# A change to a kernel

A Trainium2 kernel in raw Bass. Each change is traced through the code before it is run; then its result is given, and at the end why.

## The inputs

From the reference program:

~~~python
D_MODEL = 1024
BATCH = 1
SEQ = 256
DEPTH = 2
N_MIXERS = 2
CONV_WIDTH = 3
MLA_HEADS = 8
Q_LORA = 384
KV_LORA = 256
QK_NOPE = 128
QK_ROPE = 64
QK_HEAD = QK_NOPE + QK_ROPE
V_HEAD = 128
ROPE_THETA = 10000.0
ATTN_BLOCK = 128
PEER_HEADS = 8
PEER_KEYS = 128
PEER_EXPERTS = PEER_KEYS * PEER_KEYS
PEER_DKEY = 256
PEER_HALF = PEER_DKEY // 2
PEER_TOPK = 16
PEER_CHUNK = 128
NORM_EPS = 1e-6
kernel_name = "hybrid_shortconv_mla_peer_adaln"
_drawn_inputs = setup_inputs
def setup_inputs(seed: int = 0) -> dict:
    key = jax.random.key(seed)
    ks = jax.random.split(key, 24)
    f32 = jnp.float32
    n_conv = (DEPTH + N_MIXERS - 1) // N_MIXERS
    n_mla = DEPTH // N_MIXERS
    D = D_MODEL
    def nrm(k, shape, std):
        return jax.random.normal(k, shape, f32) * std
    def gain(k, shape):
        return 1.0 + 0.02 * jax.random.normal(k, shape, f32)
    x = jax.random.normal(ks[0], (BATCH, SEQ, D), f32)
    c = jax.random.normal(ks[1], (BATCH, D), f32)
    positions = jnp.broadcast_to(jnp.arange(SEQ, dtype=jnp.int32)[None, :], (BATCH, SEQ))
    return {
        "x": x,
        "c": c,
        "positions": positions,
        "tok_norm": gain(ks[2], (DEPTH, D)),
        "ch_norm": gain(ks[3], (DEPTH, D)),
        "ada_w": nrm(ks[4], (DEPTH, D, 6 * D), 0.5 * D ** -0.5),
        "ada_b": nrm(ks[5], (DEPTH, 6 * D), 0.02),
        "conv_in_w": nrm(ks[6], (n_conv, D, 3 * D), D ** -0.5),
        "conv_w": nrm(ks[7], (n_conv, CONV_WIDTH, D), CONV_WIDTH ** -0.5),
        "conv_out_w": nrm(ks[8], (n_conv, D, D), D ** -0.5),
        "mla_in_w": nrm(ks[9], (n_mla, D, Q_LORA + KV_LORA + QK_ROPE), D ** -0.5),
        "q_a_norm": gain(ks[10], (n_mla, Q_LORA)),
        "kv_a_norm": gain(ks[11], (n_mla, KV_LORA)),
        "q_b_w": nrm(ks[12], (n_mla, Q_LORA, MLA_HEADS * QK_HEAD), Q_LORA ** -0.5),
        "kv_b_w": nrm(ks[13], (n_mla, KV_LORA, MLA_HEADS * (QK_NOPE + V_HEAD)), KV_LORA ** -0.5),
        "q_norm": gain(ks[14], (n_mla, QK_HEAD)),
        "k_norm": gain(ks[15], (n_mla, QK_HEAD)),
        "mla_out_w": nrm(ks[16], (n_mla, MLA_HEADS * V_HEAD, D), (MLA_HEADS * V_HEAD) ** -0.5),
        "peer_q_w": nrm(ks[17], (DEPTH, D, PEER_HEADS * PEER_DKEY), D ** -0.5),
        "peer_subkeys": nrm(ks[18], (DEPTH, PEER_HEADS, 2, PEER_KEYS, PEER_HALF), PEER_HALF ** -0.5),
        "peer_u": nrm(ks[19], (DEPTH, PEER_EXPERTS, D), D ** -0.5),
        "peer_v": nrm(ks[20], (DEPTH, PEER_EXPERTS, D), 0.5),
    }
def setup_inputs(seed=0):
    import zlib
    import numpy as np
    out = dict(_drawn_inputs(seed))
    spreads = {}
    factors = {'tok_norm': 3.017,
     'ch_norm': 19.67,
     'q_a_norm': 8.0,
     'kv_a_norm': 8.0,
     'q_norm': 8.0,
     'k_norm': 8.0}
    for name, (base, spread) in spreads.items():
        noise = np.random.default_rng([zlib.crc32(name.encode()), seed]).standard_normal(out[name].shape)
        drawn = base * np.exp(spread * noise) if base else spread * noise
        out[name] = __import__('jax').numpy.asarray(drawn.astype(out[name].dtype))
    for name, factor in factors.items():
        out[name] = (out[name] * factor).astype(out[name].dtype)
    return out
~~~

## The kernel

This version passes the check below. Parts that the changes do not touch are left out, as marked.

~~~python
from contextlib import ExitStack
import numpy as np
import concourse.bass as bass
from concourse import mybir
F32 = mybir.dt.float32
F32R = mybir.dt.float32r
BF16 = mybir.dt.bfloat16
F16 = mybir.dt.float16
U32 = mybir.dt.uint32
I32 = mybir.dt.int32
ALU = mybir.AluOpType
ACT = mybir.ActivationFunctionType
AX = mybir.AxisListType
P = 128
D = 1024
KB = D // P
T = 256
TT = T // P
HEADS = 8
Q_LORA, KV_LORA, ROPE, NOPE, VH = 384, 256, 64, 128, 128
HALF_ROPE = ROPE // 2
QB, KVB = Q_LORA // P, KV_LORA // P
KEYS, TOPK = 128, 16
PAIRS = 2 * HEADS
SEL = HEADS * TOPK
EPS = 1e-6
QK_HEAD = NOPE + ROPE
RAW = 4
HI, LO = 4, 2
HI_LEAD = HI - 1
ADA = 4
ADA_FIRST = 40
QUART = KEYS // 4
AHEAD = QUART
GT = 16
DUP = 4
STEPS = ((0, 1), (2,), (3, 4), (5,))
QUAD = 4
CANDS = 64
CAND_ROWS = ((0, 0, 1, 16), (16, 1, 3, 8), (40, 4, 4, 4), (56, 8, 8, 1))
G_SCALE = 2.0 ** 14
NEG = -3.0e38
C_ID, C_ONE, C_MASK = 0, 128, 256
C_HEAD = 640
C_GROUP = C_HEAD + 15
C_FIRST = C_GROUP + 12
C_SPREAD = C_FIRST + 8
C_FREQ = C_SPREAD + 2 * P
C_N = C_FREQ + 1
V_TOK, V_CH, V_ADAB, V_CONV, V_QA, V_KVA, V_QN, V_KN = 0, 16, 32, 128, 152, 155, 157, 160
V_N = 164
STAGES = [("conv_in", 24), ("conv_out", 8), ("sel0", 24), ("ahead0", 24), ("mix0", 192), ("last0", 32),
# ... lines 53 to 63 left out
WIDTHS = {BASE["q_b"] + _j: 2 * Q_LORA for _j in range(6)} | {BASE["k_b"] + _j: 2 * KV_LORA for _j in range(4)}
TWO_PI = 2.0 * np.pi
# ... lines 66 to 68 left out
ROUND = 12582912.0
def program(nc, xT_in, c_in, pos_in, vec_in, con_in, ada_in, pan_in, key_in, iota_in, u_in, v_in, out):
    ctx = ExitStack()
    with ctx:
        def sb(name, shape, dt=F32):
            return ctx.enter_context(nc.sbuf_tensor(name, shape, dt))
        def sem(name):
            return ctx.enter_context(nc.semaphore(name))
        xT = sb("xT", [P, KB * T])
        con = sb("con", [P, C_N])
        vec = sb("vec", [P, V_N])
        eps = sb("eps", [P, 1])
        crow = sb("crow", [P, D])
        mod = sb("mod", [P, 96])
        ada_sum = sb("ada_sum", [P, 4])
# ... lines 84 to 90 left out
        arena = sb("arena", [P, 2 * QUART * T])
# ... lines 92 to 105 left out
        warm_to = sb("warm_to", [P, 1])
        act32 = ring_g[:, 0:2048]
        s_sb = ring_g[:, 2048:3200].rearrange("p (e n) -> p e n", e=3)
        pT = ring_g[:, 3200:3968].rearrange("p (e n) -> p e n", e=2)
        cosb = ring_g[:, 3584:3840]
        sinb = ring_g[:, 3840:4096]
        rms = ring_g[:, 4096:4608]
        rstd = ring_g[:, 4608:5120]
        q_sb = ring_g[:, 5120:5632].rearrange("p (e n) -> p e n", e=2)
        ang = ring_g[:, 7296:7552]
        tmp = ring_g[:, 7552:7808]
        posi = ring_g[:, 7808:8064].bitcast(I32)
        ada = arena[:, 10240:10240 + ADA * D].rearrange("p (a d) -> p a d", d=D)
        sq = arena[:, 0:2048]
        c_sb = arena[:, 2048:2048 + T]
        u_pad = arena[:, 2560:2560 + T + 2]
        conv_t = arena[:, 3072:3072 + T]
        sq_sum = arena[:, 3328:3328 + T]
        qn = arena[:, 0:2048]
        qr = arena[:, 2048:3072]
        kn = arena[:, 3072:5120]
        kr = arena[:, 5120:6144]
        vv = arena[:, 6144:8192]
        sqn = arena[:, 8192:10240]
        sqr = arena[:, 10240:11264]
        rotq = arena[:, 8192:9216]
        rot = arena[:, 11264:12288]
        sqk = arena[:, 12288:14336]
        sqkr = arena[:, 14336:14848]
        qz = arena[:, 12288:16384]
        kraw = act32[:, 0:512]
# ... lines 137 to 144 left out
        keyx = arena[:, 12288:12288 + TT * SEL].bitcast(BF16)
        row_f = arena[:, 12544:12544 + TT * SEL]
        col_f = arena[:, 12800:12800 + TT * SEL]
        from_f = arena[:, 13056:13056 + TT * SEL]
        iota_w = arena[:, 5120:5120 + KEYS * GT // 2].bitcast(BF16)
        eq = arena[:, 13312:13312 + SEL * TOPK].bitcast(BF16)
        eab = arena[:, 6144:6144 + TT * 2 * SEL]
        esum = arena[:, 6656:6656 + 16]
        top_i = arena[:, 10240:10752].bitcast(U32).rearrange("p (t n) -> p t n", t=TT)
        best_v = arena[:, 10752:11008].rearrange("p (t n) -> p t n", t=TT)
        best_p = arena[:, 11008:11264].bitcast(U32).rearrange("p (t n) -> p t n", t=TT)
        gate = arena[:, 11264:11520].rearrange("p (t n) -> p t n", t=TT)
        dec_u = arena[:, 11520:12032].bitcast(U32).rearrange("p (x n) -> p x n", x=2)
        keys = arena[:, 8192:8192 + PAIRS * KEYS]
        yrow = arena[:, 0:TT * D]
        ps = [ctx.enter_context(nc.psum_tensor(f"bank{b}", [P, 512], F32)) for b in range(8)]
        PAN = ps[0:2]
        STAT = ps[2]
        SC = ps[3:5]
        TR = ps[5:7]
        OV = ps[7]
        YB = ps[2:6]
        GB = ps[6:8]
        BC = [ps[b] for b in (0, 1, 3, 4, 5, 6)]
        ident = con[:, C_ID:C_ID + P]
        ones = con[:, C_ONE:C_ONE + P]
        s_const = sem("constants_landed")
        s_iota = sem("later_constants_landed")
        s_eps = sem("eps_set")
        s_key = sem("subkeys_landed")
        s_out = sem("output_stored")
        s_pos = sem("positions_landed")
        landed = [sem(f"panel_landed{i}") for i in range(RAW)]
        hi_done = sem("panel_hi_ready")
        lo_done = sem("panel_lo_ready")
        pan_done = sem("panel_multiplied")
        evac = {n: sem(f"evacuated_{n}") for n, _ in STAGES}
        ada_landed = [sem(f"ada_landed{i}") for i in range(ADA)]
        ada_used = sem("ada_rows_used")
        ada1_landed = sem("ada1_landed")
        ada1_used = sem("ada1_used")
        ada_seen = sem("ada_slot_seen_free")
        s_silu = sem("silu_c_ready")
# ... lines 188 to 191 left out
        sq_block = sem("block_squares_ready")
# ... lines 193 to 248 left out
        def ring(stage, j, unroll=0, it=0):
            i = BASE[stage] + j
            step = unroll // RAW * 16
            return i % RAW, i % LO, it * step + 16 * (i // RAW + 1), it * unroll + (i + 1)
        @block.sync
        def _(sp):
            def load(src, index, stage, j, unroll=0, it=0, width=D):
                slot, _, _, n = ring(stage, j, unroll, it)
                sp.wait_ge(lo_done, n)
                sp.dma_start(raw[:, slot, 0:width], src[bass.ds(index, 1), :, 0:width].rearrange("o p n -> p (o n)")
                             ).then_inc(landed[slot], 16)
            def load_panel(stage, j, unroll=0, it=0, width=D):
                load(pan_in, it * unroll + (DENSE[stage] + j), stage, j, unroll, it, width)
            def load_ada(n, row, slot):
                sp.wait_ge(ada_used, n + 1)
                sp.dma_start(ada[:, slot, :], ada_in[bass.ds(row, 1)].rearrange("o p n -> p (o n)")
                             ).then_inc(ada_landed[slot], 16)
            def load_experts(l):
                k0 = KEYS * l
# ... lines 268 to 284 left out
                with sp.Fori(0, 8) as it:
                    for j in range(4):
                        load(v_in, it * 4 + (k0 + 3 * QUART + j), f"last{l}", j, 4, it)
            sp.dma_start(crow[:], c_in.partition_broadcast(P)).then_inc(s_const, 16)
            sp.dma_start(vec[:], vec_in).then_inc(s_const, 16)
            sp.dma_start(xT[:], xT_in).then_inc(s_const, 16)
            sp.dma_start(con[:, 0:C_MASK], con_in[:, 0:C_MASK]).then_inc(s_const, 16)
            for first in (KB, 0):
# ... lines 293 to 327 left out
            sp.wait_ge(x_ready, 4)
            sp.dma_start(out, xT[:]).then_inc(s_out, 16)
            sp.wait_ge(s_out, 16)
        @block.tensor
        def _(pe):
            def product(bank, slots, col0, kb, act0, halves=None):
                for k in range(kb):
                    if halves and k % (KB // 2) == 0:
                        pe.wait_ge(halves[0], halves[1] + 1 + k // (KB // 2))
                    w = slice(col0 + k * P, col0 + (k + 1) * P)
                    a = slice((act0 + k) * T, (act0 + k + 1) * T)
                    pe.matmul(bank, w_hi[:, slots[0], w], act_hi[:, a], start=(k == 0), stop=False)
                    pe.matmul(bank, w_hi[:, slots[0], w], act_lo[:, a], start=False, stop=False)
                    last = pe.matmul(bank, w_lo[:, slots[1], w], act_hi[:, a], start=False, stop=(k == kb - 1))
                return last
            def wait_panel(stage, j, unroll=0, it=0):
                slots = wait_split(stage, j, unroll, it)
                pe.wait_ge(evac[stage], it * unroll + (j + 1))
                return slots
            def full_panel(stage, j, unroll=0, it=0, halves=None):
                slots = wait_panel(stage, j, unroll, it)
                product(PAN[j % 2][:, 0:T], slots, 0, KB, 0, halves).then_inc(pan_done, 1)
            def square_sums(n):
                for t in range(TT):
                    pe.wait_ge(sq_ready, n - 1 + t + 1)
                    for k in range(KB):
                        mm = pe.matmul(STAT[:, t * P:(t + 1) * P], ones, sq[:, t * D + k * P:t * D + (k + 1) * P],
                                       start=(k == 0), stop=(k == KB - 1))
                mm.then_inc(sum_ready, 1)
            def block_square_sum(n):
                pe.wait_ge(sq_summed, n // 2)
                pe.matmul(STAT[:, 0:T], ones, sq_sum, start=True, stop=True).then_inc(sum_ready, 1)
            def wait_split(stage, j, unroll, it):
                slot, lo_slot, _, n = ring(stage, j, unroll, it)
                pe.wait_ge(lo_done, n + RAW)
                return slot, lo_slot
            def u_panel(l, stage, j, unroll, it, nth, bank, halves=None):
                slots = wait_split(stage, j, unroll, it)
                pe.wait_ge(pan_read[l], nth)
                product(bank[:, 0:T], slots, 0, KB, 0, halves).then_inc(pan_done, 1)
            def v_panel(stage, j, unroll, it, par, e):
                slots = wait_split(stage, j, unroll, it)
                for t in range(TT):
                    a = slice(e * T + t * P, e * T + (t + 1) * P)
                    for wt, parts in ((wt_hi, (0, 1)), (wt_lo, (0,))):
                        for v in parts:
                            for n in range(2):
                                mm = pe.matmul(YB[2 * t + n][:], wt[:, par, a], (w_hi, w_lo)[v][:, slots[v], n * 512:(n + 1) * 512],
                                               start=False, stop=False, skip_group_check=True)
                mm.then_inc(pan_done, 1)
            def scatter_side(l, par, count):
                pe.wait_ge(hot_ready, count)
                pe.wait_ge(g_read, count + 1)
                hb = hot_b[:, par, :].rearrange("p (t b) -> p t b", t=GT)
                hg = hot_g[:, par, :].rearrange("p (t a) -> p t a", t=GT)
                for t in range(GT):
                    o = t % (GT // 2) * 2 * QUART
                    mm = pe.matmul(GB[t // (GT // 2)][:, o:o + 2 * QUART], hb[:, t, :], hg[:, t, :], start=True,
                                   stop=True)
                mm.then_inc(g_done, 1)
            def scatter(l, par, count):
                pe.wait_ge(hot_ready, count)
                pe.wait_ge(g_read, count)
                hb = hot_b[:, par, :].rearrange("p (t b) -> p t b", t=GT)
                hg = hot_g[:, par, :].rearrange("p (t x a) -> p t x a", x=2, t=GT)
                for t in range(GT):
                    for x in range(2):
                        mm = pe.matmul(GB[par][:, t * QUART:(t + 1) * QUART], hb[:, t, :], hg[:, t, x, :],
                                       start=(x == 0), stop=(x == 1))
                mm.then_inc(g_done, 1)
# ... lines 398 to 400 left out
                def scores(it, h, p):
                    pe.wait_ge(pan_read[l], it * 12 + (3 * h + p + 3))
                    pe.wait_ge(sc_used, it * 8 + (16 * l + 2 * h + p + 1))
                    for t in range(TT):
                        mm = pe.matmul(SC[p][:, t * P:(t + 1) * P], q_sb[:, p, t * P:(t + 1) * P],
                                       keys[:, bass.ds((it * 8 + (2 * h + p)) * KEYS, KEYS)], start=True, stop=True)
                    mm.then_inc(sc_done, 1)
# ... lines 408 to 458 left out
            def latent_sums(bank, n, k0, blocks):
                pe.wait_ge(lat_sq, n)
                for k in range(blocks):
                    mm = pe.matmul(bank[:, 0:T], ones, sqn[:, (k0 + k) * T:(k0 + k + 1) * T],
                                   start=(k == 0), stop=(k == blocks - 1))
                mm.then_inc(lat_sum, 1)
            def head_sums(bank, n, nope, rope):
                pe.wait_ge(head_sq, n)
                for h in range(HEADS):
                    pe.matmul(bank[0:HEADS, 0:T], con[:, C_HEAD + 7 - h:C_HEAD + 15 - h], nope[:, h * T:(h + 1) * T],
                              start=(h == 0), stop=False)
                for i, (src, c) in enumerate(rope):
                    mm = pe.matmul(bank[0:HEADS, 0:T], con[:, c:c + HEADS], src, start=False,
                                   stop=(i == len(rope) - 1))
                mm.then_inc(head_sum, 1)
            def attention():
# ... lines 475 to 481 left out
                for j in range(6):
                    slots = wait_panel("q_b", j)
                    product(PAN[j % 2][:, 0:T], slots, 0, QB, 0)
                    product(PAN[j % 2][:, T:2 * T], slots, Q_LORA, QB, 0).then_inc(pan_done, 1)
                pe.wait_ge(act_ready, 2)
                for j in range(4):
                    slots = wait_panel("k_b", j)
                    product(PAN[j % 2][:, 0:T], slots, 0, KVB, QB)
                    product(PAN[j % 2][:, T:2 * T], slots, KV_LORA, KVB, QB).then_inc(pan_done, 1)
                head_sums(OV, 1, sqn, [(sqr[:, (2 * x + i) * T:(2 * x + i + 1) * T], C_GROUP + 4 - 4 * i)
                                       for x in range(2) for i in range(2)])
# ... lines 493 to 573 left out
        def _(act):
            def split_hi(stage, j, unroll=0, it=0):
                slot, _, count, n = ring(stage, j, unroll, it)
                width = D if unroll else WIDTHS.get(BASE[stage] + j, D)
                act.wait_ge(landed[slot], count)
                act.wait_ge(pan_done, n)
                nc.scalar.copy(w_hi[:, slot, 0:width], raw[:, slot, 0:width]).then_inc(hi_done, 1)
            def split_act(n, c0, width):
                act.wait_ge(f32_ready, n)
                nc.scalar.copy(act_hi[:, c0:c0 + width], lat[:, c0:c0 + width]).then_inc(act_hi_ready, 1)
            def warm(func):
                nc.scalar.activation(warm_to[:], eps[:], func)
            def squares(t):
                by_block = lambda a, w: a.rearrange("p (k t) -> p k t", t=w)
                nc.scalar.activation(by_block(sq[:, t * D:(t + 1) * D], P), by_block(xT[:], T)[:, :, t * P:(t + 1) * P],
                                     ACT.Square).then_inc(sq_ready, 1)
            def rms_of(n):
                act.wait_ge(sum_ready, n)
                nc.scalar.activation(rms[:, 0:T], STAT[:, 0:T], ACT.Sqrt, bias=eps[:], scale=1.0 / D
                                     ).then_inc(rms_ready, 1)
            def normalise(n, l, s0):
                for half in range(2):
                    act.wait_ge(scaled, 2 * n - 1 + half)
                    for k in range(half * KB // 2, (half + 1) * KB // 2):
                        c = l * 48 + s0 * KB + k
                        i = nc.scalar.activation(act_hi[:, k * T:(k + 1) * T], act32[:, k * T:(k + 1) * T],
                                                 ACT.Identity, bias=mod[:, c:c + 1])
                    i.then_inc(norm_hi, 1)
            def residual_panels(stage):
                warm(ACT.Sqrt)
                for i in range(KB):
                    act.wait_ge(evac[stage], i + 3)
                    c = slice(i * T, (i + 1) * T)
                    nc.scalar.activation(sq[:, c], xT[:, c], ACT.Square).then_inc(sq_block, 1)
                    if i + HI_LEAD < KB:
                        split_hi(stage, i + HI_LEAD)
            def gelu(l, stage, j, unroll, it, bank, slot):
                act.wait_ge(pan_done, ring(stage, j, unroll, it)[3] + HI)
                nc.scalar.activation(ring_g[:, bass.ds(slot * T, T)], bank[:, 0:T], ACT.Gelu).then_inc(pan_read[l], 1)
            def copy_gates(quarter, par, count, token0):
                act.wait_ge(g_done, count + 2)
                g = arena[:, quarter % 2 * QUART * T:(quarter % 2 + 1) * QUART * T].rearrange("p (a t) -> p a t", t=T)
                nc.scalar.copy(g[:, :, bass.ds(token0, GT)], GB[par][:].rearrange("p (t a) -> p a t", a=QUART)
                               ).then_inc(g_read, 1)
            def copy_first(quarter, count, token0):
                act.wait_ge(g_done, count + 2)
                g = arena[:, quarter % 2 * QUART * T:(quarter % 2 + 1) * QUART * T].rearrange("p (a t) -> p a t", t=T)
                for n in range(2):
                    i = nc.scalar.copy(g[:, :, bass.ds(token0 + n * (GT // 2), GT // 2)],
                                       GB[n][:].rearrange("p (t x a) -> p x a t", x=2, a=QUART)[:, 0])
                i.then_inc(g_first, 1)
            def split_weighted(par, count):
                act.wait_ge(w_mul, count)
                nc.scalar.copy(wt_hi[:, par, :], w32[:]).then_inc(wt_hi_ready, 1)
            def peer(l):
                rms_of(2 * l + 2)
# ... lines 630 to 635 left out
                with act.Fori(0, 2) as it:
                    for h in range(4):
                        for j in range(3):
                            i = 3 * h + j
                            split_hi(f"sel{l}", i + HI_LEAD, 12, it)
                            if j < 2:
                                act.wait_ge(pan_done, ring(f"sel{l}", i, 12, it)[3] + HI)
                                nc.scalar.copy(q_sb[:, j, :], PAN[i % 2][:, 0:T]).then_inc(pan_read[l], 1)
                            else:
                                gelu(l, f"sel{l}", i, 12, it, PAN[i % 2], it * 4 + h)
                def ahead_u(j, unroll=0, it=0):
                    split_hi(f"ahead{l}", j + HI_LEAD, unroll, it)
                    gelu(l, f"ahead{l}", j, unroll, it, PAN[j % 2], it * 4 + (HEADS + j))
# ... lines 649 to 687 left out
                def last_body(it, end):
                    for s in range(2):
                        if not (end and s and l):
                            split_hi(f"last{l}", 2 * s + HI_LEAD, 4, it)
                        if not (end and s):
                            split_weighted(1 - s, it * 2 + (64 * l + 48 + s + 2))
                        if not (end and l):
                            split_hi(f"last{l}", 2 * s + 1 + HI_LEAD, 4, it)
                with act.Fori(0, 7) as it:
                    last_body(it, False)
                last_body(7, True)
                act.wait_ge(pan_done, ring(f"last{l}", 31)[3] + HI)
                for n in range(2):
                    i = nc.scalar.mul(yrow[:, n * 512:(n + 1) * 512], YB[n][:], 1.0 / G_SCALE)
                i.then_inc(y0_copied, 1)
                if l == 0:
                    warm(ACT.Sqrt)
                    for t in range(TT):
                        act.wait_ge(yt_added, 2 * t + 2)
                        squares(t)
            act.sem_inc(g_read, 2)
            act.wait_ge(s_const, 64)
            nc.scalar.activation(crow[:], crow[:], ACT.Silu).then_inc(s_silu, 1)
            for t in range(TT):
                squares(t)
            act.wait_ge(s_eps, 1)
            warm(ACT.Sqrt)
            rms_of(1)
            for j in range(2):
                split_hi("conv_in", j)
            normalise(1, 0, 0)
            split_hi("conv_in", 2)
            with act.Fori(0, 2) as it:
                for b in range(4):
                    for j in range(3):
                        split_hi("conv_in", 3 * b + j + HI_LEAD, 12, it)
            act.wait_ge(conv_gated, 1)
            for half in range(2):
                c = slice(half * D, (half + 1) * D)
                nc.scalar.copy(act_hi[:, c], act32[:, c]).then_inc(conv_hi, 1)
            residual_panels("conv_out")
            peer(0)
# ... lines 730 to 754 left out
            for j in range(4):
                split_hi("k_b", j + HI_LEAD)
                if j == 1:
                    act.wait_ge(evac["q_b"], 6 + 2)
                    nc.scalar.activation(sqn, qn, ACT.Square)
                    nc.scalar.activation(sqr, qr, ACT.Square).then_inc(head_sq, 1)
            split_hi("v_b", HI_LEAD)
            act.wait_ge(evac["k_b"], 4 + 2)
            nc.scalar.activation(sqk, kn, ACT.Square)
            nc.scalar.activation(sqkr, kraw, ACT.Square).then_inc(head_sq, 1)
            for i, bank in enumerate((OV, STAT)):
                act.wait_ge(head_sum, i + 1)
                nc.scalar.activation(rms[0:HEADS, i * T:(i + 1) * T], bank[0:HEADS, 0:T], ACT.Sqrt,
                                     bias=eps[0:HEADS], scale=1.0 / QK_HEAD).then_inc(head_rms, 1)
            warm(ACT.Exp)
            split_hi("v_b", 1 + HI_LEAD)
# ... lines 771 to 777 left out
            for i in range(HEADS + 3):
                if 2 <= i <= HEADS + 1:
                    act.wait_ge(p_tr, i - 1)
                    nc.scalar.copy(pT[:, i % 2, :], TR[i % 2][:, 0:384]).then_inc(p_copied, 1)
                if i < HEADS:
                    act.wait_ge(s_masked, i + 1)
# ... lines 784 to 788 left out
                if i >= 3:
                    h = i - 3
                    act.wait_ge(o_done, h + 1)
                    nc.scalar.copy(act_hi[:, h * T:(h + 1) * T], (OV, STAT)[h % 2][:, 0:T]).then_inc(o_hi, 1)
            residual_panels("mla_out")
            peer(1)
        @block.gpsimd
        def _(pool):
            def split_lo(stage, j, unroll=0, it=0):
                slot, lo_slot, _, n = ring(stage, j, unroll, it)
                width = D if unroll else WIDTHS.get(BASE[stage] + j, D)
                pool.wait_ge(hi_done, n)
                pool.wait_ge(pan_done, n + HI - LO)
                pool.tensor_tensor(w_lo[:, lo_slot, 0:width], raw[:, slot, 0:width],
                                   w_hi[:, slot, 0:width].bitcast(F32), ALU.subtract).then_inc(lo_done, 1)
            def select_panels(l):
                with pool.Fori(0, 6) as it:
                    for j in range(4):
                        split_lo(f"sel{l}", j, 4, it)
                with pool.Fori(0, 6) as it:
                    for j in range(4):
                        split_lo(f"ahead{l}", j, 4, it)
                split_lo(f"mix{l}", 0)
# ... lines 812 to 834 left out
        def _(dve):
            def split_lo(stage, j, unroll=0, it=0):
                slot, lo_slot, _, n = ring(stage, j, unroll, it)
                width = D if unroll else WIDTHS.get(BASE[stage] + j, D)
                dve.wait_ge(hi_done, n)
                dve.wait_ge(pan_done, n + HI - LO)
                dve.tensor_tensor(w_lo[:, lo_slot, 0:width], raw[:, slot, 0:width], w_hi[:, slot, 0:width].bitcast(F32),
                                  ALU.subtract).then_inc(lo_done, 1)
            def split_act(n, c0, width):
                dve.wait_ge(act_hi_ready, n)
                dve.tensor_tensor(act_lo[:, c0:c0 + width], lat[:, c0:c0 + width],
                                  act_hi[:, c0:c0 + width].bitcast(F32), ALU.subtract).then_inc(act_ready, 1)
            def wait_product(stage, j, unroll=0, it=0):
                dve.wait_ge(pan_done, ring(stage, j, unroll, it)[3] + HI)
            def mod_col(l, s):
                return l * 48 + s * KB
            def modulation(col, n):
                dve.drain()
                dve.tensor_tensor(mod[:, bass.ds(col, n)], ada_sum[:, 0:n], vec[:, bass.ds(col + V_ADAB, n)], ALU.add)
                dve.drain()
            def ada_row(row, step, it, j):
                slot = row % ADA
                dve.wait_ge(ada_landed[slot], it * (step // ADA * 16) + 16 * (row // ADA + 1))
                dve.tensor_tensor_reduce(out=ada[:, slot, :], in0=ada[:, slot, :], in1=crow[:], scale=1.0,
                                         scalar=0.0, op0=ALU.mult, op1=ALU.add, accum_out=ada_sum[:, j:j + 1]
                                         ).then_inc(ada_used, 1)
            def ada1_row(n, j):
                dve.wait_ge(ada1_landed, n * 16 + 16)
                dve.tensor_tensor_reduce(out=ada1[:], in0=ada1[:], in1=crow[:], scale=1.0, scalar=0.0, op0=ALU.mult,
                                         op1=ALU.add, accum_out=ada_sum[:, j:j + 1]).then_inc(ada1_used, 1)
            def inverse_rms(n):
                dve.wait_ge(rms_ready, n)
                dve.reciprocal(rstd[:, 0:T], rms[:, 0:T])
            def scale_x(l, g0, s0, release=True):
                sc = mod_col(l, s0 + 1)
                dve.scalar_tensor_tensor(out=gain[:], in0=mod[:, sc:sc + KB], scalar=1.0, in1=vec[:, g0:g0 + KB],
                                         op0=ALU.add, op1=ALU.mult)
                dve.drain()
                for half in range(2):
                    for k in range(half * KB // 2, (half + 1) * KB // 2):
                        c = slice(k * T, (k + 1) * T)
                        dve.scalar_tensor_tensor(out=act32[:, c], in0=xT[:, c], scalar=gain[:, k:k + 1],
                                                 in1=rstd[:, 0:T], op0=ALU.mult, op1=ALU.mult)
                    dve.drain()
                    if release:
                        dve.sem_inc(scaled, 1)
            def normalised_lo(n, l, s0):
                sh = mod_col(l, s0)
                for half in range(2):
                    dve.wait_ge(norm_hi, 2 * n - 1 + half)
                    for k in range(half * KB // 2, (half + 1) * KB // 2):
                        c = slice(k * T, (k + 1) * T)
                        i = dve.scalar_tensor_tensor(out=act_lo[:, c], in0=act32[:, c], scalar=mod[:, sh + k:sh + k + 1],
                                                     in1=act_hi[:, c].bitcast(F32), op0=ALU.add, op1=ALU.subtract)
                    i.then_inc(norm_ready, 1)
            def add_to_x(stage, l, last_count):
                dve.drain()
                dve.sem_inc(evac[stage], 2)
                dve.memset(sq_sum, 0.0)
                with dve.Fori(0, 2) as it:
                    for j in range(4):
                        if l == 0:
                            ada_row(32 + j, 4, it, j)
                        wait_product(stage, j, 4, it)
                        xk = xT[:, bass.ds((it * 4 + j) * T, T)]
                        dve.scalar_tensor_tensor(out=xk, in0=PAN[j % 2][:, 0:T],
                                                 scalar=mod[:, bass.ds(it * 4 + (j + mod_col(l, 2)), 1)], in1=xk,
                                                 op0=ALU.mult, op1=ALU.add).then_inc(evac[stage], 1)
                        dve.drain()
                        dve.wait_ge(sq_block, it * 4 + (8 * l + j + 1))
                        dve.tensor_tensor(sq_sum, sq_sum, sq[:, bass.ds((it * 4 + j) * T, T)], ALU.add)
                    if l == 0:
                        modulation(it * 4 + 32, 4)
                dve.drain()
                dve.sem_inc(sq_summed, 1)
                dve.sem_inc(x_ready, 1)
            def best_first(sets, release=0):
                for src, vals, _, _ in sets:
                    dve.max(vals[:, 0:8], src)
                dve.drain()
                for src, vals, idx, _ in sets:
                    dve.max_index(idx[:, 0:8], vals[:, 0:8], src)
                for i, (src, vals, _, spare) in enumerate(sets):
                    r = dve.match_replace(spare, vals[:, 0:8], src, NEG)
                    if i % TT == TT - 1 and i < release * TT:
                        r.then_inc(sc_used, 1)
                dve.drain()
            def best_second(sets):
                for _, vals, _, spare in sets:
                    dve.max(vals[:, 8:16], spare)
                dve.drain()
                for _, vals, idx, spare in sets:
                    dve.max_index(idx[:, 8:16], vals[:, 8:16], spare)
                dve.drain()
# ... lines 929 to 932 left out
                def halves(h):
                    return [(SC[p][:, t * P:(t + 1) * P], tops[:, t, p, :],
                             top_i[:, t, (p * HEADS + h) * TOPK:(p * HEADS + h + 1) * TOPK],
                             work[:, (2 * p + t) * P:(2 * p + t + 1) * P]) for p in range(2) for t in tiles]
                def pairs(h):
                    return [(cands[:, t, :], best_v[:, t, h * TOPK:(h + 1) * TOPK],
                             best_p[:, t, h * TOPK:(h + 1) * TOPK], cwork[:, t * CANDS:(t + 1) * CANDS]) for t in tiles]
                def add_halves():
                    for c0, i0, rows, width in CAND_ROWS:
                        dve.tensor_tensor(cands[:, :, c0:c0 + rows * width].rearrange("p t (i j) -> p t i j", j=width),
                                          tops[:, :, 0, i0:i0 + rows].unsqueeze(3).broadcast_to([P, TT, rows, width]),
                                          tops[:, :, 1, 0:width].unsqueeze(2).broadcast_to([P, TT, rows, width]), ALU.add)
                    dve.drain()
# ... lines 946 to 1025 left out
            def second_key_hots(par, count, token0):
                dve.wait_ge(g_done, count)
                dve.tensor_tensor(wide(hot_b[:, par, :]), each(ib_t, KEYS, token0), numbers(0, KEYS), ALU.is_equal)
            def first_key_hots(quarter, par, token0):
                dve.tensor_tensor(wide(hot_a[:, par, :]), each(ia_t, QUART, token0),
                                  numbers(quarter * QUART, QUART), ALU.is_equal)
                dve.drain()
                for x, g in enumerate((gh_t, gl_t)):
                    part = hot_g[:, par, :].rearrange("p (t x a r) -> p t x a r", t=GT, x=2, r=DUP)[:, :, x]
                    i = dve.tensor_tensor(part, wide(hot_a[:, par, :]), each(g, QUART, token0), ALU.mult)
                i.then_inc(hot_ready, 1)
            def add_gates(quarter, nth, token0):
                dve.wait_ge(g_first, nth)
                g = arena[:, quarter % 2 * QUART * T:(quarter % 2 + 1) * QUART * T].rearrange("p (a t) -> p a t", t=T)
                for n in range(2):
                    two = GB[n][:].rearrange("p (t x a) -> p x a t", x=2, a=QUART)
                    to = g[:, :, bass.ds(token0 + n * (GT // 2), GT // 2)]
                    i = dve.tensor_tensor(to, two[:, 1], to, ALU.add)
                i.then_inc(g_read, 1)
            def weigh(slot, key, count):
                dve.drain()
                dve.wait_ge(g_read, count)
                dve.tensor_tensor(w32[:], ring_g[:, bass.ds(slot * T, 2 * T)], arena[:, bass.ds(key * T, 2 * T)],
                                  ALU.mult).then_inc(w_mul, 1)
            def split_weighted(par, count):
                dve.wait_ge(wt_hi_ready, count)
                dve.tensor_tensor(wt_lo[:, par, :], w32[:], wt_hi[:, par, :].bitcast(F32), ALU.subtract
                                  ).then_inc(wt_ready, 1)
# ... lines 1054 to 1085 left out
                def last_body(it, end):
                    for s in range(2):
                        split_lo(f"last{l}", 2 * s + 1, 4, it)
                        if not (end and s):
                            weigh(it * 4 + (2 * s + 2), it * 4 + (QUART + 2 * s + 2), 64 * l + 64 + 2)
                        if not (end and s and l):
                            split_lo(f"last{l}", 2 * s + 2, 4, it)
                        if not (end and s):
                            split_weighted(1 - s, it * 2 + (64 * l + 48 + s + 2))
                    if l == 0:
                        ada1_row(it + 48, 0)
                        modulation(it + (ADA_FIRST + 48), 1)
# ... lines 1098 to 1116 left out
            def peer(l):
                inverse_rms(2 * l + 2)
                scale_x(l, V_CH + l * KB, 3)
                normalised_lo(2 * l + 2, l, 3)
                select(l)
                experts(l)
# ... lines 1123 to 1150 left out
            def attention():
# ... lines 1152 to 1163 left out
                def latents(n, k0, blocks):
                    r = rstd[:, (n - 1) * T:n * T]
                    dve.wait_ge(lat_rms, n)
                    dve.reciprocal(r, rms[:, (n - 1) * T:n * T])
                    dve.drain()
                    for k in range(k0, k0 + blocks):
                        lk = lat[:, k * T:(k + 1) * T]
                        dve.scalar_tensor_tensor(out=lk, in0=lk, scalar=vec[:, V_QA + k:V_QA + k + 1], in1=r,
                                                 op0=ALU.mult, op1=ALU.mult)
                    dve.drain()
                    dve.sem_inc(f32_ready, 1)
                for j in range(7):
                    wait_product("mla_in", j)
                    dst = lat[:, j * T:(j + 1) * T] if j < 5 else kraw[:, (j - 5) * T:(j - 4) * T]
                    dve.tensor_copy(dst, PAN[j % 2][:, 0:T]).then_inc(evac["mla_in"], 1)
                    if j in (QB - 1, QB + KVB - 1):
                        dve.drain()
# ... lines 1181 to 1188 left out
                for j in range(6):
                    wait_product("q_b", j)
                    dve.tensor_copy(arena[:, j * 2 * T:(j + 1) * 2 * T], PAN[j % 2][:]).then_inc(evac["q_b"], 1)
                dve.drain()
                dve.sem_inc(evac["k_b"], 2)
                for j in range(4):
                    wait_product("k_b", j)
                    dve.tensor_copy(kn[:, j * 2 * T:(j + 1) * 2 * T], PAN[j % 2][:]).then_inc(evac["k_b"], 1)
                dve.wait_ge(head_rms, 1)
                dve.reciprocal(rstd[0:HEADS, 0:T], rms[0:HEADS, 0:T]).then_inc(head_rstd, 1)
# ... lines 1199 to 1257 left out
                        c = slice(h * T, (h + 1) * T)
                        dve.tensor_tensor(act_lo[:, c], (OV, STAT)[h % 2][:, 0:T], act_hi[:, c].bitcast(F32),
                                          ALU.subtract).then_inc(o_copied, 1)
                add_to_x("mla_out", 1, 3)
            dve.memset(eps[:], EPS)
            dve.memset(zero[:].bitcast(F32), 0.0)
            dve.memset(u_pad[:, 0:2], 0.0).then_inc(s_eps, 1)
            dve.sem_inc(lo_done, RAW)
            dve.sem_inc(ada_used, ADA)
            dve.sem_inc(ada1_used, 1)
            dve.sem_inc(sc_used, 2)
            dve.wait_ge(s_const, 64)
            dve.wait_ge(s_silu, 1)
            with dve.Fori(0, 2) as it:
                for j in range(4):
                    ada_row(j, 4, it, j)
                modulation(it * 4 + KB, 4)
            inverse_rms(1)
            scale_x(0, V_TOK, 0, release=False)
            with dve.Fori(0, 2) as it:
                for j in range(4):
                    ada_row(KB + j, 4, it, j)
                modulation(it * 4, 4)
            dve.sem_inc(scaled, 2)
            normalised_lo(1, 0, 0)
            dve.sem_inc(evac["conv_in"], 2)
            with dve.Fori(0, 2) as it:
                for b in range(4):
                    ada_row(16 + 2 * b, 8, it, 2 * (b % 2))
                    wait_product("conv_in", 3 * b, 12, it)
                    dve.tensor_copy(c_sb, PAN[3 * b % 2][:, 0:T]).then_inc(evac["conv_in"], 1)
                    ada_row(17 + 2 * b, 8, it, 2 * (b % 2) + 1)
                    if b % 2:
                        modulation(it * 8 + (16 + 4 * (b // 2)), 4)
                    dve.drain()
                    wait_product("conv_in", 3 * b + 1, 12, it)
                    dve.tensor_tensor(u_pad[:, 2:2 + T], PAN[(3 * b + 1) % 2][:, 0:T], c_sb, ALU.mult
                                      ).then_inc(evac["conv_in"], 1)
                    dve.drain()
                    tap = lambda i: vec[:, bass.ds(it * 4 + (V_CONV + i * KB + b), 1)]
                    dve.tensor_scalar(conv_t, u_pad[:, 0:T], tap(0), None, ALU.mult)
                    for i in (1, 2):
                        dve.drain()
                        dve.scalar_tensor_tensor(out=conv_t, in0=u_pad[:, i:i + T], scalar=tap(i), in1=conv_t,
                                                 op0=ALU.mult, op1=ALU.add)
                    dve.drain()
                    wait_product("conv_in", 3 * b + 2, 12, it)
                    k = bass.ds((it * 4 + b) * T, T)
                    dve.tensor_tensor(act32[:, k], PAN[(3 * b + 2) % 2][:, 0:T], conv_t, ALU.mult
                                      ).then_inc(evac["conv_in"], 1)
            dve.drain()
            dve.sem_inc(conv_gated, 1)
# ... lines 1310 to 1318 left out
def shape_constants():
# ... lines 1320 to 1332 left out
    con[:, C_FREQ] = np.tile(freq.astype(np.float32), 4)
    return con
def kernel(x, c, positions, tok_norm, ch_norm, ada_w, ada_b, conv_in_w, conv_w, conv_out_w,
# ... lines 1336 to 1339 left out
    def cols(v):
        return np.ascontiguousarray(v).reshape(-1, P).T
    def panels(w):
        k, n = w.shape[0] // P, w.shape[1] // P
        return w.reshape(k, P, n, P).transpose(2, 1, 0, 3).reshape(n, P, k * P)
    def packed(p, per):
        n, _, w = p.shape
        out = np.zeros((n // per, P, D), p.dtype)
        out[:, :, 0:per * w] = p.reshape(n // per, per, P, w).transpose(0, 2, 1, 3).reshape(n // per, P, per * w)
        return out
# ... lines 1350 to 1357 left out
    rope_in = [np.tile(mla_in_w[0][:, lora + h * HALF_ROPE:lora + (h + 1) * HALF_ROPE], (1, 4)) for h in range(2)]
# ... lines 1359 to 1367 left out
    ropes = lambda v: [np.tile(v[NOPE + h * HALF_ROPE:NOPE + (h + 1) * HALF_ROPE], 4)[:, None] for h in range(2)]
    vec = np.concatenate(
        [cols(tok_norm), cols(ch_norm), cols(ada_b), cols(conv_w[0]), cols(q_a_norm), cols(kv_a_norm),
         cols(q_norm[0][0:NOPE])] + ropes(q_norm[0]) + [cols(k_norm[0][0:NOPE])] + ropes(k_norm[0]), 1)
    vec = np.pad(vec, ((0, 0), (0, V_N - vec.shape[1])))
# ... lines 1373 to 1387 left out
    ins = [nc.dram_tensor("in_" + n, a.shape, mybir.dt.from_np(a.dtype), kind="ExternalInput").ap() for n, a in arrays.items()]
    out = nc.dram_tensor("out", (P, KB * T), F32, kind="ExternalOutput").ap()
# ... lines 1390 to 1393 left out
~~~

## The check

Each version is built for the chip and then run in the instruction-level simulator with its race detector on. The run must end, and the outputs must be finite and agree with the reference within bounds. A version can fail by a data race, a semaphore race, a deadlock, NaN or inf, wrong values, a read of memory that it has not written, or a refusal by the build. The simulator fills memory that was never written with NaN and refuses most reads of bytes that still belong to an earlier tile. The race detector takes semaphore waits and drains, with what follows from them, as order. Queue order serves between TensorE's matmuls and transposes, except in the row-tile case below; on another engine it does not order a compute instruction's write after an earlier compute instruction's read, whatever the distance. It also counts as data races, when nothing orders them, two engines on one PSUM bank and 32-partition quadrant, reads included; two matmuls from different row tiles of one tiling mode into one bank and quadrant; and two Pool instructions in which different Q7 cores both read or both write the same 16 partitions, the cores being counted from each operand's start partition. A wait on an engine's compute instruction covers its earlier compute instructions. Most reads of SBUF or PSUM bytes last written under another tensor's name are refused, padding included.

## Change 1, to the kernel above

~~~diff
--- before.py
+++ after.py
@@ -118,7 +118,6 @@
         ada = arena[:, 10240:10240 + ADA * D].rearrange("p (a d) -> p a d", d=D)
         sq = arena[:, 0:2048]
         c_sb = arena[:, 2048:2048 + T]
-        u_pad = arena[:, 2560:2560 + T + 2]
         conv_t = arena[:, 3072:3072 + T]
         sq_sum = arena[:, 3328:3328 + T]
         qn = arena[:, 0:2048]
@@ -157,7 +156,10 @@
         dec_u = arena[:, 11520:12032].bitcast(U32).rearrange("p (x n) -> p x n", x=2)
         keys = arena[:, 8192:8192 + PAIRS * KEYS]
         yrow = arena[:, 0:TT * D]
-        ps = [ctx.enter_context(nc.psum_tensor(f"bank{b}", [P, 512], F32)) for b in range(8)]
+        banks = lambda b, n: ctx.enter_context(nc.psum_tensor(f"bank{b}", [P, n * 512], F32))
+        ps = [banks(b, 1) for b in range(5)]
+        pair = banks(5, 2)
+        ps += [pair[:, 0:512], pair[:, 512:1024], banks(7, 1)]
         PAN = ps[0:2]
         STAT = ps[2]
         SC = ps[3:5]
@@ -166,6 +168,10 @@
         YB = ps[2:6]
         GB = ps[6:8]
         BC = [ps[b] for b in (0, 1, 3, 4, 5, 6)]
+        silu_c = pair[:]
+        u_pad = ps[7][:, 0:T + 2]
+        conv_sum = ps[7][:, T + 2:T + 6]
+        sq_part = ps[4][:, 0:T]
         ident = con[:, C_ID:C_ID + P]
         ones = con[:, C_ONE:C_ONE + P]
         s_const = sem("constants_landed")
@@ -707,9 +713,11 @@
                         squares(t)
             act.sem_inc(g_read, 2)
             act.wait_ge(s_const, 64)
-            nc.scalar.activation(crow[:], crow[:], ACT.Silu).then_inc(s_silu, 1)
+            nc.scalar.activation(silu_c, crow[:], ACT.Silu).then_inc(s_silu, 1)
             for t in range(TT):
                 squares(t)
+            act.wait_ge(s_silu, 1)
+            nc.scalar.copy(crow[:], silu_c)
             act.wait_ge(s_eps, 1)
             warm(ACT.Sqrt)
             rms_of(1)
@@ -848,15 +856,15 @@
                 dve.wait_ge(pan_done, ring(stage, j, unroll, it)[3] + HI)
             def mod_col(l, s):
                 return l * 48 + s * KB
-            def modulation(col, n):
-                dve.drain()
-                dve.tensor_tensor(mod[:, bass.ds(col, n)], ada_sum[:, 0:n], vec[:, bass.ds(col + V_ADAB, n)], ALU.add)
+            def modulation(col, n, sums=ada_sum):
+                dve.drain()
+                dve.tensor_tensor(mod[:, bass.ds(col, n)], sums[:, 0:n], vec[:, bass.ds(col + V_ADAB, n)], ALU.add)
                 dve.drain()
             def ada_row(row, step, it, j):
                 slot = row % ADA
                 dve.wait_ge(ada_landed[slot], it * (step // ADA * 16) + 16 * (row // ADA + 1))
-                dve.tensor_tensor_reduce(out=ada[:, slot, :], in0=ada[:, slot, :], in1=crow[:], scale=1.0,
-                                         scalar=0.0, op0=ALU.mult, op1=ALU.add, accum_out=ada_sum[:, j:j + 1]
+                dve.tensor_tensor_reduce(out=ada[:, slot, :], in0=ada[:, slot, :], in1=silu_c, scale=1.0,
+                                         scalar=0.0, op0=ALU.mult, op1=ALU.add, accum_out=conv_sum[:, j:j + 1]
                                          ).then_inc(ada_used, 1)
             def ada1_row(n, j):
                 dve.wait_ge(ada1_landed, n * 16 + 16)
@@ -890,21 +898,22 @@
             def add_to_x(stage, l, last_count):
                 dve.drain()
                 dve.sem_inc(evac[stage], 2)
-                dve.memset(sq_sum, 0.0)
-                with dve.Fori(0, 2) as it:
-                    for j in range(4):
-                        if l == 0:
-                            ada_row(32 + j, 4, it, j)
-                        wait_product(stage, j, 4, it)
-                        xk = xT[:, bass.ds((it * 4 + j) * T, T)]
-                        dve.scalar_tensor_tensor(out=xk, in0=PAN[j % 2][:, 0:T],
-                                                 scalar=mod[:, bass.ds(it * 4 + (j + mod_col(l, 2)), 1)], in1=xk,
-                                                 op0=ALU.mult, op1=ALU.add).then_inc(evac[stage], 1)
-                        dve.drain()
-                        dve.wait_ge(sq_block, it * 4 + (8 * l + j + 1))
-                        dve.tensor_tensor(sq_sum, sq_sum, sq[:, bass.ds((it * 4 + j) * T, T)], ALU.add)
+                for j in range(KB):
                     if l == 0:
-                        modulation(it * 4 + 32, 4)
+                        ada_row(32 + j, 0, 0, j % 4)
+                    wait_product(stage, j)
+                    xk = xT[:, j * T:(j + 1) * T]
+                    dve.scalar_tensor_tensor(out=xk, in0=PAN[j % 2][:, 0:T], scalar=mod[:, mod_col(l, 2) + j:mod_col(l, 2) + j + 1],
+                                             in1=xk, op0=ALU.mult, op1=ALU.add).then_inc(evac[stage], 1)
+                    dve.drain()
+                    dve.wait_ge(sq_block, 8 * l + j + 1)
+                    sqk = sq[:, j * T:(j + 1) * T]
+                    if j == 0:
+                        dve.tensor_copy(sq_part, sqk)
+                    else:
+                        dve.tensor_tensor(sq_part if j < KB - 1 else sq_sum, sq_part, sqk, ALU.add)
+                    if l == 0 and j % 4 == 3:
+                        modulation(29 + j, 4, conv_sum)
                 dve.drain()
                 dve.sem_inc(sq_summed, 1)
                 dve.sem_inc(x_ready, 1)
@@ -1271,13 +1280,13 @@
             with dve.Fori(0, 2) as it:
                 for j in range(4):
                     ada_row(j, 4, it, j)
-                modulation(it * 4 + KB, 4)
+                modulation(it * 4 + KB, 4, conv_sum)
             inverse_rms(1)
             scale_x(0, V_TOK, 0, release=False)
             with dve.Fori(0, 2) as it:
                 for j in range(4):
                     ada_row(KB + j, 4, it, j)
-                modulation(it * 4, 4)
+                modulation(it * 4, 4, conv_sum)
             dve.sem_inc(scaled, 2)
             normalised_lo(1, 0, 0)
             dve.sem_inc(evac["conv_in"], 2)
@@ -1288,7 +1297,7 @@
                     dve.tensor_copy(c_sb, PAN[3 * b % 2][:, 0:T]).then_inc(evac["conv_in"], 1)
                     ada_row(17 + 2 * b, 8, it, 2 * (b % 2) + 1)
                     if b % 2:
-                        modulation(it * 8 + (16 + 4 * (b // 2)), 4)
+                        modulation(it * 8 + (16 + 4 * (b // 2)), 4, conv_sum)
                     dve.drain()
                     wait_product("conv_in", 3 * b + 1, 12, it)
                     dve.tensor_tensor(u_pad[:, 2:2 + T], PAN[(3 * b + 1) % 2][:, 0:T], c_sb, ALU.mult
~~~

### Trace

1. The hunks, in order.
- `u_pad` leaves `arena`.
- PSUM allocation: banks 5 and 6 become one tensor `bank5` of [128, 1024] fp32; `ps[5]`, `ps[6]` are its slices.
- New PSUM names: `silu_c` (banks 5 and 6), `u_pad` (bank 7, columns 0:258), `conv_sum` (bank 7, 258:262), `sq_part` (bank 4, 0:256).
- ScalarE: Silu writes `silu_c`; after `squares`, `act.wait_ge(s_silu, 1)` and a copy of `silu_c` into `crow`.
- `modulation` takes `sums`; `ada_row` reads `silu_c` and accumulates into `conv_sum`.
- `add_to_x` is unrolled; the running sum goes through `sq_part`; the `sq_sum` memset is removed.
- The three early `modulation` calls pass `conv_sum`.

2. PSUM space. Five banks, one tensor of 1024 × 4 = 4096 bytes, one bank: 8 × 2048 = 16384 bytes per partition, exactly the capacity. Bank 7 holds 262 of 512 columns, with `u_pad` and `conv_sum` disjoint.

3. Are the new operands legal? The Trainium skill, "PSUM — Partial Sum Buffer", states that VectorE and ScalarE write PSUM with 4-byte dtypes and that a VectorE instruction takes at most one tensor input from PSUM.
- `ada_row`: `in0=ada` SBUF, `in1=silu_c` PSUM, accumulator fp32 into PSUM. One PSUM input.
- `dve.tensor_tensor(u_pad[:, 2:2 + T], PAN[...], c_sb, ...)`: one PSUM input, fp32 PSUM output at byte 8.
- Taps: `in0=u_pad[:, i:i + T]` PSUM, `tap(i)` and `conv_t` SBUF.
- `modulation`: `conv_sum` PSUM, `vec` SBUF.
- `sq_part` add: `sq_part` PSUM, `sqk` SBUF.
- `silu_c` spans two banks. The Trainium skill, "Advanced Engine Details and Errata", states that trn2 reads several PSUM banks in one instruction; 1024 is below ScalarE's 4K PSUM free size. For the two-bank write the Trainium skill does not say more than that size, so a refusal there is a small open risk.

4. Who writes `silu_c` before its first read? `nc.scalar.activation(silu_c, crow[:], ACT.Silu).then_inc(s_silu, 1)`, after `act.wait_ge(s_const, 64)`. VectorE has `dve.wait_ge(s_silu, 1)` before its first `ada_row`; ScalarE has `act.wait_ge(s_silu, 1)` before the copy. Both reads follow the write, and the same wait orders the write of `crow` after Silu's read of it. `s_silu` has one increment, so both waits are unambiguous.

5. Are the two readers of banks 5 and 6 ordered against each other?
- ScalarE stream: Silu (`s_silu` = 1), `squares(0)`, `squares(1)`, wait `s_silu`, `nc.scalar.copy(crow[:], silu_c)` with no increment, wait `s_eps`, `warm`, `rms_of(1)`.
- VectorE stream: memsets, `sem_inc`s, `dve.wait_ge(s_const, 64)`, `dve.wait_ge(s_silu, 1)`, then the first `Fori(0, 2)`.
- Trip it=0: `ada_row(0..3, 4, 0, j)`, slots 0..3, each waits `ada_landed[slot]` ≥ 0 + 16 = 16. Trip it=1: ≥ 16 + 16 = 32. Each of these eight instructions reads all of `silu_c`, 128 partitions, both banks.
- Does anything put those eight reads after the copy? Their waits are `s_const` (DMAs), `s_silu` (the Silu, which precedes the copy) and `ada_landed`. The loads behind `ada_landed` wait on `ada_used`, which only VectorE raises (`dve.sem_inc(ada_used, ADA)` and `ada_row`). The first VectorE wait on a ScalarE instruction later than the copy is `dve.wait_ge(rms_ready, 1)` in `inverse_rms(1)`, after both trips.
- Does anything put the copy after those reads? Its own wait is `s_silu`; `squares` contains no wait. Nothing from VectorE reaches it: `s_eps` is awaited after the copy and is raised before any `ada_row`.
- The call sites of `load_ada` are in left-out lines of the sync block; the printed `load_ada` waits on `ada_used` only.
- The check counts two engines on one bank and quadrant as a race, reads included. The Trainium skill, "PSUM — Partial Sum Buffer", reports the same collision for a ScalarE read beside a VectorE read. The copy and the eight early `ada_row` reads share banks 5 and 6 in all four quadrants with no order in either direction: a data race.

6. Later `ada_row` reads. Rows 8..15, 16..31 and 32..39 come after `inverse_rms(1)`. `rms_ready` is raised by a ScalarE instruction after the copy, and a wait on an engine's compute instruction covers its earlier compute instructions, so these are ordered. Does TensorE overwrite banks 5, 6 before row 39? `YB`, `GB`, `TR`, `BC` belong to `peer` and `attention`, which follow `add_to_x("conv_out", ...)` on the data path; their waits are partly left out.

7. `crow` for `ada1_row`. It reads `crow`, now written by the copy. Its printed call is in `last_body`, long after `rms_ready` ≥ 1. Other calls are left out (experts, mix_body). `modulation(it + (ADA_FIRST + 48), 1)` keeps the default `ada_sum`, which `ada1_row` writes.

8. `conv_sum`. First loop: columns 0..3 written by four `ada_row`s, `dve.drain()`, read, `dve.drain()`. Conv loop: b=0 writes columns 0, 1; b=1 writes 2, 3 and reads 0:4; b=2, 3 repeat. All four columns are written before each read, and the drains in `modulation` order both directions.

9. `u_pad`. `dve.memset(u_pad[:, 0:2], 0.0)` writes the pad under `bank7`; columns 2:258 are written each b, then `dve.drain()`, then read at offsets 0, 1, 2. The next write follows two drains. Only VectorE touches bank 7 in this phase; `OV` and `GB[1]` come later.

10. `add_to_x` counts. `ada_row(32 + j, 0, 0, ...)`: `it * (0) + 16 * (row // 4 + 1)` gives 144 for rows 32..35 and 160 for 36..39. Before: it=0 gave 144, it=1 gave 16 + 144 = 160. Equal. `wait_product(stage, j)` waits `BASE + j + 1 + HI`, as `it * 4 + j` did. `sq_block`: 8l + j + 1, from 1 to 8 and 9 to 16, unchanged. `modulation(29 + j)`: 32 at j=3, 36 at j=7, as before.

11. `sq_part` chain. j=0 copies, j=1..6 accumulate, j=7 writes `sq_sum` = `sq_part` + block 7, so the removed memset is not needed, and no wait went with it. Each access at j+1 is separated from j by the `dve.drain()` after the `scalar_tensor_tensor`. The final drain precedes `sem_inc(sq_summed, 1)`. Bank 4 is also `SC[1]`, `YB[2]` and a `BC` bank. For l=0 TensorE's `scores` follows `sq_summed` through the norm chain. For l=1 the attention uses of bank 4 are left out.

12. Weighing. The build is likely to accept the operands of step 3. Indices, counts and first writes close in steps 4 and 6 to 11. Step 5 does not close: no wait orders `nc.scalar.copy(crow[:], silu_c)` against the first eight `ada_row` reads, on any schedule, and it is met at the start of the run. The forecast is a data race on banks 5 and 6.

Verdict before the run: it fails with a data race (chance of passing: 6 in 100).

### Result

The version failed with a data race.

~~~text
PsumBankConflict: PSUM bank conflict (core 0): DVE READ(bank5) and the earlier Activation READ(bank5) both use PSUM bank 5, partitions 0-31, and nothing orders them: the earlier instruction is Activation instruction #4 and engine DVE is only synchronized with Activation instructions through #1.
Prior Instruction I-6792 : ACT TensorCopy wait:S[silu_c_ready]>=1 out=[dt.float32@crow_set:[[1024, 128], [1, 1024]]] in=[dt.float32@bank5_set:[[1024, 128], [1, 1024]]] 
Current Instruction I-9309 : DVE TENSOR_TENSOR_REDUCE wait:S[ada_landed0]>=R[DVE_tmp_9306] out=[dt.float32@arena_set+10240:[[16384, 128], [1, 1024]], dt.float32@bank7_set+258:[[512, 128], [1, 1]]] in=[dt.float32@arena_set+10240:[[16384, 128], [1, 1024]], dt.float32@bank5_set:[[1024, 128], [1, 1024]], 0, 1] isa_opcode=174 verify=True op_name=TENSOR_TENSOR_REDUCE rd1_en=True subdim=0 shape=CustomDveShape.TTSS imm2=0.0 row=1 perf_max=0 stateful=False 
~~~

## Trying a fix

Step 5 found it. Activation instruction #4, I-6792, is the `crow` copy; I-9309 is the first `ada_row`, reading bank 5. DVE is synchronized only through #1, the Silu. The copy must raise `s_silu` to 2 and VectorE must await 2, covering every later reader.

~~~diff
--- before.py
+++ after.py
@@ -718,5 +718,5 @@
                 squares(t)
             act.wait_ge(s_silu, 1)
-            nc.scalar.copy(crow[:], silu_c)
+            nc.scalar.copy(crow[:], silu_c).then_inc(s_silu, 1)
             act.wait_ge(s_eps, 1)
             warm(ACT.Sqrt)
@@ -1277,5 +1277,5 @@
             dve.sem_inc(sc_used, 2)
             dve.wait_ge(s_const, 64)
-            dve.wait_ge(s_silu, 1)
+            dve.wait_ge(s_silu, 2)
             with dve.Fori(0, 2) as it:
                 for j in range(4):
~~~

The wait for 2 puts all `ada_row` reads of banks 5 and 6 after the copy. ScalarE's wait for 1 stays unambiguous, because the second increment is ordered after it. No cycle arises: `squares` and the copy need nothing from VectorE. The remaining risk is a fault hidden until now, such as the new use of bank 4 after attention or the two-bank tensor in left-out lines; both look likely to hold. Chance of passing: 85 in 100.

The patched version passed the check.

The run confirms that the patched version passes; it was not run on a chip. The patch cures the fault and keeps every part of the change. It also puts VectorE's first rows after both `squares` calls, which the rule does not need: with the same increment and wait, the copy could stand right after ScalarE's wait, before `squares`. "Must" is too strong: any wait that orders the copy before the eight early rows, or those rows before the copy, removes the race. The forecast's "likely to hold" rested partly on left-out lines, as it said.

## Why change 1 failed

The deciding rule stands in the check and in the page that step 5 cites: two engines on one bank and quadrant collide even when both read. In the original kernel `ada_row` read `crow` in SBUF, after the same `s_silu` wait, so no bank was shared. A chip would be harmed where the two reads meet in one bank and quadrant at the same time: that page reports a `PSUM_COLLISION` error and wrong read data. Whether they meet there was not tried on a chip.

The trace in hindsight. Step 5 decided it and holds: it found the copy and the eight early `ada_row` reads unordered in both directions and applied the read-against-read rule.

One sentence of step 3 is false: the Trainium skill does say more on a two-bank write than the 4K size. Its page "PSUM — Partial Sum Buffer" refers to the rule on an operand's partitions, whose notes report fp32 ScalarE writes to PSUM, measured on trn2, with the second block in the next bank of the same partition. The forecast did not depend on this.

The doubt of step 3 is settled for the build: the two-bank ScalarE write was accepted; on a chip it is not run. Step 5 noted the left-out `load_ada` call sites; the failing run shows that they supplied no order. Steps 6, 7 and 11 rested partly on left-out attention and expert lines. The patched version keeps `sq_part`, `u_pad`, `conv_sum` and all `silu_c` reads, and the check finds no second fault there. The trace named none.

To carry over. When an operand moves from SBUF to PSUM, list every engine that touches its banks, and find an order between any two accesses by different engines to one bank and quadrant, reads included. A shared wait on the producer orders each reader after the write, not the readers against each other.
